# A change to a kernel

A Trainium2 kernel in raw Bass. Each change is traced through the code before it is run; then its result is given, and at the end why.

## The inputs

From the reference program:

~~~python
D_MODEL = 1024
BATCH = 1
SEQ = 512
DEPTH = 2
HEAD_DIM = 64
A_HEADS = 8
A_KV_HEADS = 2
B_GROUPS = ((128, 1), (512, 4), (2048, 16))
B_HEADS_PER_GROUP = 4
B_HEADS = len(B_GROUPS) * B_HEADS_PER_GROUP
GRID_W = 64
ROPE_THETA = 10000.0
Q_BLOCK = 128
N_EXPERTS = 16
N_GROUPS = 4
EXPERTS_PER_GROUP = N_EXPERTS // N_GROUPS
TOP_K = 2
D_EXPERT = 256
LN_EPS = 1e-5
RMS_EPS = 1e-6
DN_ALPHA = (2.0 * DEPTH) ** 0.25
DN_BETA = (8.0 * DEPTH) ** -0.25
A_Q = A_HEADS * HEAD_DIM
A_KV = A_KV_HEADS * HEAD_DIM
B_W = B_HEADS * HEAD_DIM
B_OUT = B_HEADS_PER_GROUP * HEAD_DIM
N_IN = A_Q + 2 * A_KV + 3 * B_W + 2 * D_MODEL
IN_SPLITS = (A_Q, A_Q + A_KV, A_Q + 2 * A_KV, A_Q + 2 * A_KV + B_W,
             A_Q + 2 * A_KV + 2 * B_W, A_Q + 2 * A_KV + 3 * B_W)
EPS = 1e-6
D_FF = 4 * D_MODEL
N_EVEN = (DEPTH + 1) // 2
N_ODD = DEPTH // 2
CHUNK = 128
BLOCK_Q = 128
REL_BUCKETS = 32
REL_MAX_DIST = 128
N_BIAS_HEADS = 8
SSD_D_INNER = D_MODEL
SSD_HEAD_DIM = 64
SSD_GROUPS = 4
def setup_inputs(seed=0):
    out = dict(first_inputs(seed))
    for name, value in second_inputs(seed + 1).items():
        if name != "x":
            out[name + "_2"] = value
    return out
def setup_inputs(seed=0):
    import zlib
    import numpy as np
    out = dict(_drawn_inputs(seed))
    spreads = {}
    factors = {'b_ada': 3.191,
     'q_norm_g': 8.0,
     'k_norm_g': 21.918,
     'router_bias': 2.669,
     'e_conv_b_2': 5.899,
     'e_D_2': 16.072,
     'o_sinks_2': 8.0}
    for name, (base, spread) in spreads.items():
        noise = np.random.default_rng([zlib.crc32(name.encode()), seed]).standard_normal(out[name].shape)
        drawn = base * np.exp(spread * noise) if base else spread * noise
        out[name] = jnp.asarray(drawn.astype(out[name].dtype))
    for name, factor in factors.items():
        out[name] = (out[name] * factor).astype(out[name].dtype)
    return out
~~~

## The kernel

This version passes the check below. Parts that the changes do not touch are left out, as marked.

~~~python
import itertools
import math
from contextlib import ExitStack, contextmanager
import numpy as np
import concourse.bass as bass
from concourse import mybir
F32 = mybir.dt.float32
F32R = mybir.dt.float32r
ALU = mybir.AluOpType
ACT = mybir.ActivationFunctionType
AX = mybir.AxisListType.X
P = 128
S = 512
NT = S // P
D = 1024
KD = D // P
# ... lines 17 to 23 left out
N_EXP, EPG, D_EXP = 16, 4, 256
SIDE = 128
BLOCKS = (2 * S + N_EXP * (P - 1)) // P
# ... lines 27 to 30 left out
HALF = 2048
# ... lines 32 to 34 left out
BIAS_W = 640
# ... lines 36 to 47 left out
def stage(nc, names):
    nc.reset_free_semaphores(sorted(nc.free_semaphores))
    with ExitStack() as c:
        sems = [c.enter_context(nc.semaphore(fresh(n))) for n in names.split()]
# ... lines 52 to 55 left out
        nc.multi_engine_barrier(nc.engines, sems_to_clear=range(nums[0], nums[-1] + 1))
def bcast(ap, axis, n):
    u = ap.unsqueeze(axis)
    return u.to_broadcast([n if i == axis else d for i, d in enumerate(u.shape)])
def chain(pe, out, lhs, rhs, ks, first=True, last=True):
    for i, k in enumerate(ks):
        mm = pe.matmul(out, lhs(k), rhs(k), start=first and i == 0, stop=last and i == len(ks) - 1)
# ... lines 63 to 73 left out
class Weights:
# ... lines 75 to 77 left out
        self.landed, (self.high, self.low, self.read) = sems[0:2], sems[2:5]
# ... lines 79 to 86 left out
    def split_high(self, act, u, i, dmas, words=HALF):
        act.wait_ge(self.landed[i], dmas)
        act.wait_ge(self.read, 2 * u + i + 1)
        self.k.nc.scalar.copy(self.k.parts[0][:, i, 0:words], self.k.ring[:, i, 0:words]).then_inc(self.high, 1)
    def start_low(self, pool):
        pool.nop().then_inc(self.low, 2)
    def split_low(self, pool, u, i, words=HALF):
        pool.wait_ge(self.high, 2 * u + i + 1)
        self.k.nc.gpsimd.tensor_tensor(self.k.parts[1][:, i, 0:words], self.k.ring[:, i, 0:words],
                                       self.k.parts[0][:, i, 0:words].bitcast(F32), ALU.subtract).then_inc(self.low, 1)
# ... lines 97 to 105 left out
    def low_ready(self, pe, u, i):
        pe.wait_ge(self.low, 2 * u + i + 3)
# ... lines 108 to 111 left out
    def part(self, a, i, kt, n):
        return self.k.parts[a][:, i, 0:kt * n].rearrange("p (k n) -> p k n", k=kt)
def pair_of(nc, c, name, shape, side=None):
    return tuple(c.enter_context(nc.sbuf_tensor(fresh(name + e), shape, F32R, side=side)) for e in ("_hi", "_lo"))
def constants():
# ... lines 117 to 151 left out
    hot = np.zeros((33, BIAS_W), f)
# ... lines 153 to 170 left out
class Core:
    def __init__(self, nc, c, A, K):
        self.nc, self.A, self.K = nc, A, K
        sb = lambda n, s: c.enter_context(nc.sbuf_tensor(fresh(n), s, F32))
        self.x = sb("x_res", [P, NT, D])
        self.ring = sb("ring", [P, 2, HALF])
        self.parts = tuple(c.enter_context(nc.sbuf_tensor(n, [P, 2, HALF], F32R)) for n in ("w_hi", "w_lo"))
        self.ident = sb("ident_sb", [P, P])
        self.mod = sb("mod", [P, 48])
        self.cond = sb("cond", [P, 2, KD])
        self.ps = c.enter_context(nc.psum_tensor("ps", [P, 8, 512], F32))
# ... lines 182 to 191 left out
        self.scratch = nc.dram_tensor("scratch", [4 * S * D], F32, kind="Internal").ap()
# ... lines 193 to 204 left out
    for part, others in ((0, (0, 1)), (1, (0,))):
# ... lines 206 to 213 left out
def feature_unit(k, pe, W, hT, u, b, before=None):
# ... lines 215 to 228 left out
def start_up(k, x_source, w, b):
    nc, A = k.nc, k.A
    with ExitStack() as c:
        craw = c.enter_context(nc.sbuf_tensor(fresh("craw"), [P, 2, KD], F32))
        slots = c.enter_context(nc.sbuf_tensor(fresh("first_slots"), [P, 4, KD, 512], F32))
        acc = c.enter_context(nc.sbuf_tensor(fresh("first_acc"), [P, 4, 512], F32))
        H = 8
        hot, rel = c.enter_context(nc.sbuf_tensor(fresh("hot"), [33, BIAS_W], F32)), c.enter_context(nc.sbuf_tensor(fresh("rel"), [33, H], F32))
# ... lines 237 to 298 left out
class SideColumns:
    NAMES = "cols0_landed cols1_landed cols_sum cols_step"
    COUNT = 12
    def __init__(self, k, c, sems, which, width):
        self.k, self.which, self.width = k, which, width
        self.landed, (self.sum, self.step) = sems[0:2], sems[2:4]
        self.slots = c.enter_context(k.nc.sbuf_tensor(fresh("cols_slots"), [P, 2, KD, width], F32))
        self.acc = c.enter_context(k.nc.sbuf_tensor(fresh("cols_acc"), [P, self.COUNT * width], F32))
# ... lines 307 to 311 left out
    def work(self, dve, s, i, round_, at):
        V, slot, acc, cond = self.k.nc.vector, self.slots[:, i], self.acc[:, bass.ds(at, self.width)], self.k.cond[:, self.which, :]
# ... lines 314 to 319 left out
class Handover:
    NAMES = ("row_landed rows_made row_out tile_done y_out half_sq y_sum y_root x_added x_sq x_root in_made turned high_out low_out "
             "gate_out hand_step")
    def __init__(self, k, c, sems, y, out, xn, junk, sums=None, gains=None, rows=None, whole=False, late_rows=None):
        sb = lambda name, s: c.enter_context(k.nc.sbuf_tensor(fresh(name), s, F32))
        self.k, self.y, self.out, self.xn, self.junk, self.sums, self.gains, self.whole = k, y, out, xn, junk, sums, gains, whole
# ... lines 326 to 335 left out
        ps = self.k.ps
# ... lines 337 to 406 left out
    def high(self, act, t):
# ... lines 408 to 419 left out
        V, y, x = self.k.nc.vector, self.y[:, t, :], self.k.x[:, t, :]
# ... lines 421 to 424 left out
    def modulate(self, dve, t, link):
        V, xn = self.k.nc.vector, self.xn[:, t % 2, :]
# ... lines 427 to 447 left out
def by_tile(k, pe, W, u, hand, src, kt):
    half = kt // 2
    wv = [[W.part(a, i, half, 512) for a in range(2)] for i in range(2)]
    def part(t, i):
        for a, others in ((0, (0, 1)), (1, (0,))):
            (W.low_ready if a else W.high_ready)(pe, u, i)
            for q in range(half):
                for o in others:
                    mm = pe.matmul(k.ps[:, 4 + t, :], src[o][:, half * i + q, t * P:(t + 1) * P], wv[i][a][:, q, :],
                                   start=i == 0 and a == 0 and q == 0 and o == 0, stop=i == 1 and a == 1 and q == half - 1)
        return mm
# ... lines 459 to 556 left out
class Heads:
    NAMES = "start_done gated sq_made ms_made rooted y_made turned high_out low_out head_step"
    def __init__(self, k, c, sems, src, out, nh, before=None, after=None, column=None, row=None, squares=None):
        sb = lambda name, s: c.enter_context(k.nc.sbuf_tensor(fresh(name), s, F32))
        self.k, self.src, self.out, self.nh, self.before, self.after, self.column, self.row = k, src, out, nh, before, after, column, row
# ... lines 562 to 593 left out
        V, y, m = self.k.nc.vector, self.src[:, t, :], self.ms[:, t, :]
# ... lines 595 to 599 left out
        ins = V.tensor_tensor(self.per_head(y), self.per_head(y), bcast(m, 2, D // self.nh), ALU.mult)
# ... lines 601 to 613 left out
    def high(self, act, t):
# ... lines 615 to 621 left out
    def low(self, dve, t):
        dve.wait_ge(self.high_out, t + 1)
        V, cols = self.k.nc.vector, slice(t * P, (t + 1) * P)
        lo, hi = self.out[1][:, :, cols], self.out[0][:, :, cols].bitcast(F32)
# ... lines 626 to 629 left out
def norm_projection(k, w, y, first, heads, ahead, next_ahead, hand_of=None):
    nc = k.nc
    half = KD // 2
    with ExitStack() as c:
# ... lines 634 to 638 left out
        y_done, row_in = sems[15:17]
        hand, mod = hand_of(c, sems[17:]) if hand_of is not None else (None, None)
        row = None
        if hand is not None:
            y_done = hand.y_out
# ... lines 644 to 678 left out
        def _(pe):
            pe.nop().then_inc(W.read, 2)
            wv = [[W.part(a, i, half, 512) for a in range(2)] for i in range(2)]
            def part(t, i):
                pe.wait_ge(H.high_out, t + 1)
                W.high_ready(pe, 0, i)
                for a, o in ((0, 0), (0, 1), (1, 0)):
                    if o:
                        pe.wait_ge(H.low_out, t + 1)
                    if a:
                        W.low_ready(pe, 0, i)
                    for q in range(half):
                        mm = pe.matmul(k.ps[:, t, :], out[o][:, half * i + q, t * P:(t + 1) * P], wv[i][a][:, q, :],
                                       start=i == 0 and a == 0 and o == 0 and q == 0, stop=i == 1 and a == 1 and q == half - 1)
                return mm
# ... lines 694 to 805 left out
class SidePieces:
# ... lines 807 to 809 left out
    def __init__(self, k, c, sems, which, src, dst, slots=4):
        self.n = slots
        self.k, self.which, self.src, self.dst = k, which, src, dst
        self.landed, self.stored, (self.used, self.step) = sems[0:4], sems[4:6], sems[6:8]
        self.slots = c.enter_context(k.nc.sbuf_tensor(fresh("pieces"), [P, self.n, self.ROWS, self.WIDTH], F32))
        self.acc = c.enter_context(k.nc.sbuf_tensor(fresh("piece_sums"), [P, 2, self.WIDTH], F32))
# ... lines 816 to 824 left out
    def work(self, dve, j):
        V, (s, r) = self.k.nc.vector, divmod(j, self.EACH)
        slot, acc, cond = self.slots[:, j % self.n], self.acc[:, s % 2, :], self.k.cond[:, self.which(s), :]
# ... lines 828 to 849 left out
        sb = lambda n_, s: c.enter_context(k.nc.sbuf_tensor(fresh(n_), s, F32))
# ... lines 851 to 879 left out
        V, k, n, nr, bcol, out = self.k.nc.vector, self.k, self.n, self.nr, self.bcol, self.out
# ... lines 881 to 892 left out
        sb = lambda n, s, t=F32: c.enter_context(k.nc.sbuf_tensor(fresh(n), s, t))
        self.k = k
        self.wr, self.wp = sb("wr", [P, KD, N_EXP]), pair_of(k.nc, c, "wr", [P, KD, N_EXP])
        self.rb, self.before = sb("rb", [P, N_EXP]), sb("before_sb", [P, 4, 4])
# ... lines 897 to 908 left out
        V = self.k.nc.vector
# ... lines 910 to 917 left out
def norm_to_hT(k, out, rms, eps, scale, shift, affine=None, store=None, src=None, mod=None, router=None, ahead=None, reload=None):
# ... lines 919 to 922 left out
    with ExitStack() as c:
        sb = lambda n, s: c.enter_context(nc.sbuf_tensor(fresh(n), s, F32))
        xn = k.ring[:].rearrange("p b n -> p (b n)").rearrange("p (t d) -> p t d", t=NT)
# ... lines 926 to 959 left out
        def _(dve):
# ... lines 961 to 1014 left out
            for q in range(KD):
                dve.wait_ge(high_out, q + 1)
                hi, lo = out[0][:, q, :].bitcast(F32), out[1][:, q, :]
# ... lines 1018 to 1105 left out
    U = len(plan)
# ... lines 1107 to 1109 left out
        sb = lambda n, s: c.enter_context(nc.sbuf_tensor(fresh(n), s, F32))
# ... lines 1111 to 1271 left out
def order_v0(k, v0c, v0):
    n = BG * (HD + 1)
    back = k.scratch[0:S * n]
# ... lines 1275 to 1291 left out
def attention(k, groups, loads=(), space=None, late=(), ahead=None, warm=12, round_at=None):
    nc = k.nc
    with ExitStack() as c:
        sb = lambda n, s: c.enter_context(nc.sbuf_tensor(fresh(n), s, F32))
# ... lines 1296 to 1366 left out
        def _(act):
# ... lines 1368 to 1391 left out
            for i in range(N + 1):
# ... lines 1393 to 1398 left out
                if v >= 0 and by_act[v]:
# ... lines 1400 to 1402 left out
                    nc.scalar.copy(pT[v % 2], k.ps[:, 2 + v % 2, :]).then_inc(t_act, 1)
# ... lines 1404 to 1462 left out
def branches(k, w_in, wa, wb, wo, hT, T, tail_of, sums, b, g1, g2, ahead, w_side):
# ... lines 1464 to 1468 left out
    with ExitStack() as c:
        sb = lambda n, s: c.enter_context(nc.sbuf_tensor(fresh(n), s, F32))
# ... lines 1471 to 1476 left out
        (block, *sems, gate_out, moved, rows_landed, rows_done, rows_out, f_in, f_done, ob_done, t_done, o_high, o_low,
# ... lines 1478 to 1484 left out
        U = [T["U0"][:], T["U12"][:, :, 0], T["U12"][:, :, 1]]
# ... lines 1486 to 1525 left out
        def _(act):
            def split(u, i):
                W.split_high(act, u, i, 16 * (u + 1) if u < 4 else 64 + 32 * (u - 3), 1536 if u >= 4 else HALF)
            def transposed_high(q):
                act.wait_ge(t_done, q + 1)
                nc.scalar.copy(oT[0][:, q, :], k.ps[:, q % 4, :]).then_inc(o_high, 1)
            act.nop().then_inc(W.high, 1)
# ... lines 1533 to 1548 left out
            for h in range(4):
                for m in (2 * h, 2 * h + 1):
                    act.wait_ge(pair_sum, m + 1)
                    nc.scalar.copy(mT[0][:, m, :], tmp[:, 0, m % 2, :]).then_inc(m_high, 1)
# ... lines 1553 to 1558 left out
        def _(pe):
# ... lines 1560 to 1569 left out
            def heads_a(i):
# ... lines 1571 to 1573 left out
                for q in range(4):
                    for t in range(NT):
                        mm = pe.transpose(k.ps[:, q, t * P:(t + 1) * P], T["oa"][:, t, q * P:(q + 1) * P], k.ident[:])
                    mm.then_inc(t_done, 1)
# ... lines 1578 to 1586 left out
            for q in range(2):
# ... lines 1588 to 1590 left out
                mm.then_inc(t_done, 1)
# ... lines 1592 to 1608 left out
        def _(dve):
# ... lines 1610 to 1651 left out
            def low_of(q):
                dve.wait_ge(o_high, q + 1)
                V.tensor_tensor(oT[1][:, q, :], k.ps[:, q % 4, :], oT[0][:, q, :].bitcast(F32), ALU.subtract).then_inc(o_low, 1)
# ... lines 1655 to 1661 left out
            def merge_low(m):
                dve.wait_ge(m_high, m + 1)
                V.tensor_tensor(mT[1][:, m, :], tmp[:, 0, m % 2, :], mT[0][:, m, :].bitcast(F32), ALU.subtract).then_inc(merged, 1)
# ... lines 1665 to 1680 left out
def out_projection(k, hT, wo, g1, affine, scale, shift, router, early, ahead):
    nc = k.nc
    with ExitStack() as c:
        sb = lambda n, s: c.enter_context(nc.sbuf_tensor(fresh(n), s, F32))
        more = pair_of(nc, c, "w_out_more", [P, 2, HALF])
        gb, xn, exact, tmp = sb("gb", [P, 2, D]), sb("x_normed", [P, 2, D]), sb("modulated", [P, 2, D]), sb("tmp_o", [P, 2, 512])
# ... lines 1687 to 1695 left out
        part = lambda n, a, i: (k.parts, more)[n][a][:, i, :]
# ... lines 1697 to 1714 left out
        def _(pe):
            def product_of(t, n):
                o = k.ps[:, 2 * t + n, :]
                w = [[part(n, a, i).rearrange("p (k n) -> p k n", k=4) for i in range(2)] for a in range(2)]
                for i in range(2):
                    pe.wait_ge(high, 2 * n + i + 1)
# ... lines 1721 to 1754 left out
        def _(act):
            def split_high(n, i):
                if n:
                    act.wait_ge(landed[i], 16)
                else:
                    act.wait_ge(k.ahead[i], ahead)
                nc.scalar.copy(part(n, 0, i), raw(n, i)).then_inc(high, 1)
# ... lines 1762 to 1770 left out
            def modulate(t):
# ... lines 1772 to 1780 left out
                nc.scalar.copy(hT[0][:, :, tile(t)], u).then_inc(high_out, 1)
            act.nop().then_inc(high, 1)
# ... lines 1783 to 1796 left out
        def _(dve):
            link = Link(dve, step)
            V = nc.vector
            def split_low(n, i):
                dve.wait_ge(high, 2 * n + i + 1)
                V.tensor_tensor(part(n, 1, i), raw(n, i), part(n, 0, i).bitcast(F32), ALU.subtract).then_inc(low, 1)
# ... lines 1803 to 1830 left out
            def low_part(t):
                if t in by_scalar:
                    dve.wait_ge(high_out, by_scalar.index(t) + 1)
                V.tensor_tensor(hT[1][:, :, tile(t)], in_blocks(t), hT[0][:, :, tile(t)].bitcast(F32), ALU.subtract).then_inc(low_out, 1)
# ... lines 1835 to 1873 left out
class BlockUnits:
# ... lines 1875 to 1880 left out
        self.place = {u: s for s, u in enumerate(self.order)}
    def read(self, kind, b):
        return self.place[kind, b] + 1
    def slot(self, s):
        return s % RAW
    def turn(self, s):
        return (s - RAW) // RAW + 1
    def previous(self, s):
# ... lines 1889 to 1895 stand in the diff
        self.k, self.wg, self.wu = k, wg, wu
        self.raw_sep, self.yb, self.xb = sb("raw_sep", [P, 2, HALF]), sb("y_block", [P, 2, D]), sb("x_block", [P, 2, D])
        self.units = BlockUnits()
    def first(self, s):
        return self.raw_sep[:, s, :] if s < 2 else (self.xb, self.yb)[s - 2][:].rearrange("p b n -> p (b n)")
# ... lines 1901 to 1905 left out
def moe(k, l, hT, wg, wu, wd, grow, router, early):
    nc = k.nc
    G = N_EXP // EPG
    U = BlockUnits()
    with ExitStack() as c:
# ... lines 1911 to 1917 stand in the diff
        sel = sb("sel_r", [P, NT * G, EPG])
        gt, eq = sb("gt_r", [P, NT * G, EPG, EPG]), sb("eq_r", [P, NT * G, EPG, EPG])
        top = sb("top_r", [P, NT * G, EPG])
        grp, gm, den = sb("grp_r", [P, NT, G]), sb("gm_r", [P, NT, G]), sb("den_r", [P, NT])
        nb, start, shift = sb("nb_r", [P, N_EXP]), sb("start_r", [P, N_EXP]), sb("shift_r", [P, N_EXP])
        slot = sb("slot_r", [P, NT, N_EXP])
        pick, total = sb("pick_r", [P, 2, NT]), sb("total_r", [P, NT])
        rows = sb("rows_r", [P, 2, NT], mybir.dt.int32)
        of_f, of = sb("of_f", [P, BLOCKS - N_EXP]), sb("of_r", [P, BLOCKS - N_EXP], mybir.dt.int32)
# ... lines 1927 to 1933 stand in the diff
        raw = lambda s: early.first(s) if s < RAW else raw_sep[:, U.slot(s), :] if U.slot(s) < 2 else k.ring[:, U.slot(s) - 2, :]
        def part(a, s):
            q = s % PARTS
            if q < 2:
# ... lines 1938 to 1951 stand in the diff
        NB = BLOCKS
        def low_ready(eng, s):
            eng.wait_ge(low_dve, s + 1)
        @block.sync
        def _(sp):
            expert = {b: b for b in range(N_EXP)}
            def x_rows(b):
                if b >= DIRECT + 2:
                    sp.wait_ge(t_done, b - 1)
                sp.dma_start(xb[:, b % 2, :], k.slots_x[b * P:(b + 1) * P, :]).then_inc(x_landed[b % 2], 16)
            for s, (kind, b) in enumerate(U.order):
                if s < RAW:
                    continue
                if s == RAW + 2:
                    sp.wait_ge(scattered, 128 * l + 128)
                    low_ready(sp, 2)
                    x_rows(DIRECT)
                    x_rows(DIRECT + 1)
                    sp.wait_ge(of_done, 1)
                if U.previous(s) is not None:
                    low_ready(sp, U.previous(s))
                if kind == "A" and N_EXP <= b + 1 < NB:
                    n = b + 1 - N_EXP
                    expert[b + 1] = bass.ds(sp.value_load(of[0:1, n:n + 1], min_val=0, max_val=N_EXP - 1), 1)
                e, dst, done = expert[b] if b >= N_EXP else slice(b, b + 1), raw(s), raw_landed[U.slot(s)]
                if kind == "C":
# ... lines 1978 to 1985 left out
        def _(pool):
            pool.wait_ge(rows_done, 1)
            for t in range(NT):
                pool.wait_ge(x_rows_out, t + 1)
                for i in range(2):
                    nc.gpsimd.indirect_dma_start(k.slots_x, bass.IndirectOffsetOnAxis(rows[:, i, t:t + 1], 0), xn[:, t, :], None).then_inc(scattered, 16)
            low_ready(pool, len(U.order) - 1)
            for i in range(2):
                pool.wait_ge(y_stored[i], 16 * ((NB + 1 - i) // 2))
# ... lines 1995 to 1999 left out
        def _(pe):
# ... lines 2001 to 2008 left out
            def rows_back(t):
                if t >= 2:
                    pe.wait_ge(x_rows_out, t - 1)
                for q in range(KD):
# ... lines 2013 to 2015 left out
                    if q == KD - 1:
                        mm.then_inc(back, 1)
# ... lines 2018 to 2029 left out
                mm = pe.matmul(k.ps[:, 3, (r + 1) * N_EXP:NT * N_EXP], ones[:], bcast(m[:, r, :], 1, NT - 1 - r), start=False, stop=r == NT - 2)
            mm.then_inc(ranked, 1)
# ... lines 2032 to 2050 stand in the diff
            def gate_up(b, kind, first, last):
                s, o = U.place[kind, b], k.ps[:, b % 2, :]
                pe.wait_ge(high, s + 1)
                for q in range(4):
                    for a in range(2):
                        mm = pe.matmul(o, xT[b % 2][a][:, q + (4 if last else 0), :], gu(0, s, q), start=first and q == 0 and a == 0, stop=False)
                low_ready(pe, s)
# ... lines 2058 to 2103 stand in the diff
                if s < RAW:
                    act.wait_ge(k.first_units, 128 * l + 128)
                else:
                    act.wait_ge(raw_landed[U.slot(s)], 32 * U.turn(s))
                if s >= PARTS:
                    act.wait_ge(unit_read, s - PARTS + 1)
                nc.scalar.copy(part(0, s), raw(s)).then_inc(high, 1)
            def features_high(b):
# ... lines 2112 to 2118 stand in the diff
            nc.scalar.activation(sT[:], k.ps[0:N_EXP, 0, :], ACT.Sigmoid).then_inc(score, 1)
            split_high(0)
            row_tile(0)
            split_high(1)
            row_tile(1)
            split_high(2)
# ... lines 2125 to 2145 stand in the diff
                if b + 1 < NB and U.place["B", b + 1] >= RAW:
                    split_high(U.place["B", b + 1])
                if NB - NT - 2 <= b < NB - 2:
                    x = k.x[:, b - (NB - NT - 2), :]
# ... lines 2150 to 2159 stand in the diff
        def _(dve):
            link = Link(dve, step)
            V = nc.vector
            V.tensor_copy(ident_r[:], k.ident[:]).then_inc(ident_done, 1)
            V.tensor_scalar(ones[:], k.ident[:], 0.0, 1.0, ALU.mult, ALU.add).then_inc(ones_done, 1)
# ... lines 2165 to 2168 left out
            def split_low(s):
                dve.wait_ge(high, s + 1)
                if s >= PARTS:
                    dve.wait_ge(unit_read, s - PARTS + 1)
                V.tensor_tensor(part(1, s), raw(s), part(0, s).bitcast(F32), ALU.subtract).then_inc(low_dve, 1)
# ... lines 2174 to 2202 left out
            link(V.scalar_tensor_tensor(shift[:], start[:], float(P), to_overflow, ALU.mult, ALU.add))
            link(V.tensor_scalar(slot[:], rank, P + 0.5, None, ALU.is_gt))
            link(V.tensor_tensor(slot[:], slot[:], bcast(shift[:], 1, NT), ALU.mult))
            link(V.tensor_tensor(slot[:], slot[:], rank, ALU.add))
            link(V.tensor_tensor(slot[:], slot[:], bcast(first_row, 1, NT), ALU.add))
            link(V.tensor_tensor(slot[:], slot[:], mask, ALU.mult))
            link(V.tensor_reduce(pick[:, 1, :], slot[:], AX, ALU.max))
# ... lines 2210 to 2218 stand in the diff
            link(V.tensor_tensor(fit, bcast(nb[0:1], 1, NO), bcast(overflow[0:1], 2, N_EXP), ALU.is_le))
            link(V.tensor_reduce(of_f[0:1], fit, AX, ALU.add))
            link(V.tensor_scalar(of_f[0:1], of_f[0:1], N_EXP - 1.0, None, ALU.min))
            V.tensor_copy(of[0:1], of_f[0:1]).then_inc(of_done, 1)
            link(V.tensor_tensor(slot[:], slot[:], bcast(pick[:, 1, :], 2, N_EXP), ALU.is_equal))
            link(V.tensor_tensor(slot[:], slot[:], mask, ALU.mult))
            link(V.tensor_tensor(mask, mask, slot[:], ALU.subtract))
            link(V.tensor_tensor(slot[:], slot[:], sc[:], ALU.mult))
            link(V.tensor_tensor(mask, mask, sc[:], ALU.mult))
            link(V.tensor_reduce(wts[:, 1, :], slot[:], AX, ALU.add))
            link(V.tensor_reduce(wts[:, 0, :], mask, AX, ALU.add))
# ... lines 2230 to 2262 stand in the diff
                    split_low(U.place["C", b])
                    dve.wait_ge(sg_done, b + 1)
# ... lines 2265 to 2270 stand in the diff
                dve.wait_ge(got[t], 32 * l + 32)
                for i in range(2):
                    src = k.ring[:, t // 2, (t % 2) * D:(t % 2 + 1) * D] if i == 0 else raw_sep[:, t // 2, (t % 2) * D:(t % 2 + 1) * D]
                    link(V.scalar_tensor_tensor(k.x[:, t, :], src, wts[:, i, t:t + 1], k.x[:, t, :], ALU.mult, ALU.add))
def first_layer(k, l, last_store):
    nc, A = k.nc, k.A
# ... lines 2277 to 2280 left out
        sb = lambda n, s: c.enter_context(nc.sbuf_tensor(fresh(n), s, F32))
# ... lines 2282 to 2454 left out
def conv_projection(k, w, hT, xbc, z, T, side_of, ahead):
    nc, A = k.nc, k.A
    plan = [(3072, SSD_HEADS, "few")] + [(1024 + 512 * s, 512, "xbc") for s in range(4)] + [(512 * s, 512, "z") for s in range(2)]
    U = len(plan)
    until = (2, 4, 6, 8, 10, 11, 12)
    pieces = [range(a, b) for a, b in zip((0,) + until, until)]
    with ExitStack() as c:
        sb = lambda n, s: c.enter_context(nc.sbuf_tensor(fresh(n), s, F32))
# ... lines 2463 to 2467 left out
        (block, *sems, free_act, free_dve, in_landed, par_landed, small_t, dt_out, taps_out, first_tap, conv_done, silu_done, t_done, t_out,
# ... lines 2469 to 2504 left out
        def _(pe):
            def small_ones(i):
# ... lines 2507 to 2512 left out
                pe.transpose(k.ps[:, 2, 0:80], raw[:], k.ident[0:80, 0:80]).then_inc(small_t, 1)
# ... lines 2514 to 2524 left out
            def token_major(bank, q0):
                for q in range(q0, q0 + 4):
                    for t in range(NT):
                        mm = pe.transpose(k.ps[:, bank + q - q0, t * P:(t + 1) * P], xbc[:, q, 3 + t * P:3 + (t + 1) * P], k.ident[:])
                    mm.then_inc(t_done, 1)
# ... lines 2530 to 2564 left out
        def _(act):
# ... lines 2566 to 2572 left out
            def token_major(bank, q0):
                for q in range(q0, q0 + 4):
                    act.wait_ge(t_done, q + 1)
                    dst = T["xh"][:, :, q * P:(q + 1) * P] if q < 8 else T["Bt"][:, :, q - 8, :]
                    nc.scalar.copy(dst, k.ps[:, bank + q - q0, :].rearrange("p (t n) -> p t n", t=NT)).then_inc(t_out, 1)
# ... lines 2578 to 2591 left out
            for u in range(1, U + 1):
# ... lines 2593 to 2600 left out
                if u == 2:
                    act.wait_ge(small_t, 1)
                    nc.scalar.copy(dt[:], k.ps[:, 1, 0:NT * SSD_HEADS].rearrange("p (t h) -> p t h", t=NT)).then_inc(dt_out, 1)
# ... lines 2604 to 2634 left out
        def _(dve):
# ... lines 2636 to 2659 left out
            def sums_to_factors():
# ... lines 2661 to 2666 left out
                V.tensor_tensor(dte[:], etot[:], cs[:], ALU.subtract).then_inc(sums_out, 1)
# ... lines 2668 to 2699 left out
def mlp(k, w1, w2, hT, y, ahead, side_of=None, mod=None, next_ahead=None, store=None):
    nc = k.nc
    with ExitStack() as c:
# ... lines 2703 to 2707 left out
        C = 4
        sb = lambda name, s: c.enter_context(nc.sbuf_tensor(fresh(name), s, F32))
        side = SideColumns(k, c, sems[22:], 1, 256) if side_of is not None else None
        xn, junk = sb("x_normed", [P, 2, D]), sb("squares", [P, 2, 512])
        gains = side.slots[:].rearrange("p a b n -> p (a b n)")[:, 0:2 * D].rearrange("p (a d) -> p a d", a=2) if side is not None else None
        hand = Handover(k, c, sems[5:22], y, hT if side is not None else None, xn, junk, side.acc[:] if side is not None else None, gains)
        @block.sync
        def _(sp):
# ... lines 2716 to 2731 left out
            if side is not None:
                sp.wait_ge(W.low, 8 * C + 2)
# ... lines 2734 to 2740 left out
        def _(act):
            act.nop().then_inc(W.high, 2)
# ... lines 2743 to 2837 left out
        sb = lambda n, s: c.enter_context(nc.sbuf_tensor(fresh(n), s, F32))
# ... lines 2839 to 2845 left out
        (block, front, seg_done, dec_done, m_done, back, y_out, x_made, xd_done, aged, st_done, skip_done, step) = c.enter_context(stage(
            nc, "front seg_done dec_done m_done back y_out x_made xd_done aged st_done skip_done step"))
# ... lines 2848 to 2977 left out
        sb = lambda n, s: c.enter_context(nc.sbuf_tensor(fresh(n), s, F32))
# ... lines 2979 to 3086 left out
    nc, A = k.nc, k.A
# ... lines 3088 to 3106 left out
        sb = lambda n, s: c.enter_context(nc.sbuf_tensor(fresh(n), s, F32))
# ... lines 3108 to 3126 left out
def retention(k, T, y, next_ahead, ahead):
    nc = k.nc
    H = RET_HEADS
    with ExitStack() as c:
        sb = lambda n, s: c.enter_context(nc.sbuf_tensor(fresh(n), s, F32))
# ... lines 3132 to 3134 left out
        block, in_landed, front, s_done, back, y_out, st_done, step = c.enter_context(
# ... lines 3136 to 3194 left out
    nc, A = k.nc, k.A
# ... lines 3196 to 3198 left out
    U = len(plan)
# ... lines 3200 to 3202 left out
        sb = lambda n, s: c.enter_context(nc.sbuf_tensor(fresh(n), s, F32))
# ... lines 3204 to 3362 left out
    nc, A = k.nc, k.A
# ... lines 3364 to 3366 left out
        sb = lambda n, s: m.enter_context(nc.sbuf_tensor(fresh(n), s, F32))
# ... lines 3368 to 3408 left out
    nc, A = k.nc, k.A
    mid = k.scratch[2 * S * D:3 * S * D]
    with ExitStack() as c:
        sb = lambda n, s: c.enter_context(nc.sbuf_tensor(fresh(n), s, F32))
# ... lines 3413 to 3471 left out
~~~

## The check

Each version is built for the chip and then run in the instruction-level simulator with its race detector on. The run must end, and the outputs must be finite and agree with the reference within bounds. A version can fail by a data race, a semaphore race, a deadlock, NaN or inf, wrong values, a read of memory that it has not written, or a refusal by the build. The simulator fills memory that was never written with NaN and refuses most reads of bytes that still belong to an earlier tile.

## Change 1, to the kernel above

~~~diff
--- before.py
+++ after.py
@@ -1889,7 +1889,7 @@
         return None if s in (6, 7) else s - RAW
     def halves(self, s):
         return self.order[s][1], slice(0, 4) if self.order[s][0] == "A" else slice(4, 8)
-RAW, PARTS, DIRECT = 4, 6, 2
+RAW, PARTS, DIRECT = 4, 6, 1
 class ExpertBuffers:
     def __init__(self, k, c, wg, wu):
         sb = lambda n, s: c.enter_context(k.nc.sbuf_tensor(fresh(n), s, F32))
@@ -1911,7 +1911,7 @@
         sb = lambda n, s, t=F32: c.enter_context(nc.sbuf_tensor(fresh(n), s, t))
         rb, before, first_of, tri = router.rb, router.before, router.first_of, router.tri
         more_rows, overflow, first_row, to_overflow, place = (router.steps[:, a:b] for a, b in ((0, 3), (3, 10), (10, 26), (26, 42), (42, 42 + P)))
-        hot = sb("hot_r", [P, DIRECT, NT, P])
+        hot = sb("hot_r", [P, NT, P])
         ones, tri_r, ident_r = (sb(n, [P, P], F32R) for n in ("ones_r", "tri_r", "ident_r"))
         chosen = sb("chosen_r", [P, NT * N_EXP], F32R)
         sc, sT = sb("sc_r", [P, NT, N_EXP]), sb("sT_r", [N_EXP, S])
@@ -1927,7 +1927,8 @@
         wts = sb("wts_r", [P, 2, NT])
         xb, yb, raw_sep = early.xb, early.yb, early.raw_sep
         xT = [pair_of(nc, c, "xT", [P, KD, P]) for _ in range(2)]
-        sg, act_t = sb("sg", [P, 2, D_EXP]), sb("act_t", [P, 2, D_EXP])
+        sg_act = sb("sg_act", [P, 4, D_EXP])
+        sg, act_t, picked = sg_act[:, 0:2, :], sg_act[:, 2:4, :], sg_act[:].rearrange("p b n -> p (b n)")
         aT = [pair_of(nc, c, "aT", [P, 2, P]) for _ in range(2)]
         more = pair_of(nc, c, "w_more", [P, 2, HALF])
         xn = k.ring[:].rearrange("p b n -> p (b n)").rearrange("p (t d) -> p t d", t=NT)
@@ -1938,14 +1939,13 @@
                 return k.parts[a][:, q, :]
             return more[a][:, q - 2, :] if q < 4 else hT[a][:, 4 * (q - 4):4 * (q - 3), :].rearrange("p k n -> p (k n)")
         features = lambda ap: ap[:].rearrange("p (b q) n -> p b (q n)", b=2)
-        x_bank = lambda b: 5 if b == 1 else 2
         back_banks = lambda t: k.ps[:, 5:7, :] if t % 2 == 0 else k.ps[:, 0:2, :]
         gu = lambda a, s, kk: part(a, s).rearrange("p (g k n) -> p g k n", g=2, k=4)[:, :, kk, :]
         (block, ones_done, ident_done, score, score_t, mask_done, ranked, rows_done, of_done,
-         raw0, raw1, raw2, raw3, x0_landed, x1_landed, high, low_dve, unit_read, t_done, xh_done, xs_done, back, x_rows_out, hot_done, x_scaled,
+         raw0, raw1, raw2, raw3, x0_landed, x1_landed, high, low_dve, unit_read, t_done, xh_done, xs_done, back, x_rows_out, hot_done, pick_done, picked_out, x_scaled,
          sg_done, act_done, at_done, ah_done, al_done, y_done, y0_stored, y1_stored, step) = c.enter_context(
             stage(nc, "ones_done ident_done score score_t mask_done ranked rows_done of_done "
-                      "raw0 raw1 raw2 raw3 x0_landed x1_landed high low_dve unit_read t_done xh_done xs_done back x_rows_out hot_done x_scaled "
+                      "raw0 raw1 raw2 raw3 x0_landed x1_landed high low_dve unit_read t_done xh_done xs_done back x_rows_out hot_done pick_done picked_out x_scaled "
                       "sg_done act_done at_done ah_done al_done y_done y0_stored y1_stored step"))
         raw_landed, x_landed, y_stored = (raw0, raw1, raw2, raw3), (x0_landed, x1_landed), (y0_stored, y1_stored)
         scattered, *got = k.row_moves
@@ -2032,19 +2032,20 @@
             rows_back(2)
             rows_back(3)
             keep_busy(6)
-            def pick_features(b):
-                if b == 0:
-                    pe.wait_ge(hot_done, 1)
-                    pe.wait_ge(x_rows_out, NT)
-                for q in range(KD):
-                    o = k.ps[:, x_bank(b) + q // 4, (q % 4) * P:(q % 4 + 1) * P]
+            def pick_rows():
+                pe.wait_ge(hot_done, 1)
+                for n in range(2):
                     for t in range(NT):
-                        mm = pe.matmul(o, xn[:, t, :].rearrange("p (f k) -> p k f", k=KD)[:, q, :], hot[:, b, t, :], start=t == 0, stop=t == NT - 1)
-                mm.then_inc(t_done, 1)
+                        pe.wait_ge(x_rows_out, max(t + 1, 3))
+                        mm = pe.matmul(k.ps[:, 5 + n, :], hot[:, t, :], xn[:, t, n * 512:(n + 1) * 512], start=t == 0, stop=t == NT - 1)
+                mm.then_inc(pick_done, 1)
             def to_features(b):
-                pe.wait_ge(x_landed[b % 2], 16 * ((b - DIRECT) // 2) + 16)
-                pe.wait_ge(xs_done, b)
-                v = xb[:, b % 2, :].rearrange("p (f k) -> p k f", k=KD)
+                if b < DIRECT:
+                    pe.wait_ge(picked_out, 1)
+                else:
+                    pe.wait_ge(x_landed[b % 2], 16 * ((b - DIRECT) // 2) + 16)
+                    pe.wait_ge(xs_done, b)
+                v = (picked if b < DIRECT else xb[:, b % 2, :]).rearrange("p (f k) -> p k f", k=KD)
                 for q in range(KD):
                     mm = pe.transpose(k.ps[:, 2 + q // 4, (q % 4) * P:(q % 4 + 1) * P], v[:, q, :], k.ident[:])
                 mm.then_inc(t_done, 1)
@@ -2058,46 +2059,57 @@
                 for q in range(4):
                     mm = pe.matmul(o, xT[b % 2][0][:, q + (4 if last else 0), :], gu(1, s, q), start=False, stop=last and q == 3)
                 return mm
-            for b in range(DIRECT):
-                pick_features(b)
-            for b in range(NB + 1):
-                v = b - 1
-                if DIRECT <= b < NB - 1:
+            def act_back(v):
+                pe.wait_ge(act_done, v + 1)
+                if v >= 1:
+                    pe.wait_ge(al_done, v)
+                av = act_t[:, v % 2, :].rearrange("p (n f) -> p f n", f=2)
+                for f in range(2):
+                    mm = pe.transpose(k.ps[:, 4, (2 * (v % 2) + f) * P:(2 * (v % 2) + f + 1) * P], av[:, f, :], k.ident[:])
+                mm.then_inc(at_done, 1)
+            def down(v):
+                s = U.place["C", v]
+                pe.wait_ge(ah_done, v + 1)
+                pe.wait_ge(al_done, v + 1)
+                pe.wait_ge(high, s + 1)
+                if v >= 1:
+                    pe.wait_ge(y_done, v)
+                w = [part(a, s).rearrange("p (f n) -> p f n", f=2) for a in range(2)]
+                for n in range(2):
+                    for f in range(2):
+                        for a in range(2):
+                            pe.matmul(k.ps[:, 5 + n, :], aT[v % 2][a][:, f, :], w[0][:, f, n * 512:(n + 1) * 512], start=f == 0 and a == 0, stop=False)
+                low_ready(pe, s)
+                for n in range(2):
+                    for f in range(2):
+                        mm = pe.matmul(k.ps[:, 5 + n, :], aT[v % 2][0][:, f, :], w[1][:, f, n * 512:(n + 1) * 512], start=False, stop=f == 1)
+                mm.then_inc(unit_read, 1)
+            def first_half(b):
+                pe.wait_ge(xs_done, b + 1)
+                if b >= 2:
+                    pe.wait_ge(act_done, b - 1)
+                gate_up(b, "A", True, False).then_inc(unit_read, 1)
+            def second_half(b):
+                gate_up(b, "B", False, True).then_inc(unit_read, 1)
+            pick_rows()
+            to_features(0)
+            first_half(0)
+            second_half(0)
+            act_back(0)
+            to_features(1)
+            first_half(1)
+            second_half(1)
+            to_features(2)
+            down(0)
+            for b in range(2, NB + 1):
+                if b < NB - 1:
                     to_features(b + 1)
                 if b < NB:
-                    pe.wait_ge(xs_done, b + 1)
-                    if b >= 2:
-                        pe.wait_ge(act_done, b - 1)
-                    gate_up(b, "A", True, False).then_inc(unit_read, 1)
-                if v >= 0:
-                    pe.wait_ge(act_done, v + 1)
-                    if v >= 1:
-                        pe.wait_ge(al_done, v)
-                    av = act_t[:, v % 2, :].rearrange("p (n f) -> p f n", f=2)
-                    for f in range(2):
-                        mm = pe.transpose(k.ps[:, 4, (2 * (v % 2) + f) * P:(2 * (v % 2) + f + 1) * P], av[:, f, :], k.ident[:])
-                    mm.then_inc(at_done, 1)
+                    first_half(b)
+                act_back(b - 1)
                 if b < NB:
-                    gate_up(b, "B", False, True).then_inc(unit_read, 1)
-                if b == DIRECT - 1:
-                    to_features(b + 1)
-                if v >= 0:
-                    s = U.place["C", v]
-                    pe.wait_ge(ah_done, v + 1)
-                    pe.wait_ge(al_done, v + 1)
-                    pe.wait_ge(high, s + 1)
-                    if v >= 1:
-                        pe.wait_ge(y_done, v)
-                    w = [part(a, s).rearrange("p (f n) -> p f n", f=2) for a in range(2)]
-                    for n in range(2):
-                        for f in range(2):
-                            for a in range(2):
-                                pe.matmul(k.ps[:, 5 + n, :], aT[v % 2][a][:, f, :], w[0][:, f, n * 512:(n + 1) * 512], start=f == 0 and a == 0, stop=False)
-                    low_ready(pe, s)
-                    for n in range(2):
-                        for f in range(2):
-                            mm = pe.matmul(k.ps[:, 5 + n, :], aT[v % 2][0][:, f, :], w[1][:, f, n * 512:(n + 1) * 512], start=False, stop=f == 1)
-                    mm.then_inc(unit_read, 1)
+                    second_half(b)
+                down(b - 1)
         @block.scalar
         def _(act):
             def split_high(s):
@@ -2112,7 +2124,7 @@
                 act.wait_ge(t_done, b + 1)
                 if b >= 2:
                     act.wait_ge(unit_read, U.read("B", b - 2))
-                nc.scalar.copy(features(xT[b % 2][0]), k.ps[:, x_bank(b):x_bank(b) + 2, :]).then_inc(xh_done, 1)
+                nc.scalar.copy(features(xT[b % 2][0]), k.ps[:, 2:4, :]).then_inc(xh_done, 1)
             def row_tile(t):
                 act.wait_ge(back, t + 1)
                 nc.scalar.copy(xn[:, t, :].rearrange("p (b n) -> p b n", b=2), back_banks(t)).then_inc(x_rows_out, 1)
@@ -2125,21 +2137,22 @@
             row_tile(2)
             split_high(3)
             row_tile(3)
-            for b in range(DIRECT):
-                features_high(b)
+            act.wait_ge(pick_done, 1)
+            nc.scalar.copy(picked.rearrange("p (b n) -> p b n", b=2), k.ps[:, 5:7, :]).then_inc(picked_out, 1)
+            features_high(0)
             for b in range(NB + 1):
                 v = b - 1
-                if DIRECT <= b < NB - 1:
+                if 2 <= b < NB - 1:
                     features_high(b + 1)
-                if b + 1 < NB and U.place["A", b + 1] >= RAW:
+                if 2 <= b and b + 1 < NB:
                     split_high(U.place["A", b + 1])
                 if v >= 0:
                     act.wait_ge(at_done, v + 1)
                     if v >= 2:
                         act.wait_ge(unit_read, U.read("C", v - 2))
                     nc.scalar.copy(aT[v % 2][0][:].rearrange("p f n -> p (f n)"), k.ps[:, 4, 256 * (v % 2):256 * (v % 2 + 1)]).then_inc(ah_done, 1)
-                if b == DIRECT - 1:
-                    features_high(b + 1)
+                if b == 1:
+                    features_high(1)
                 if b >= 2:
                     act.wait_ge(y_done, b - 1)
                     act.dma_start(k.slots_y[(b - 2) * P:(b - 1) * P, :], yb[:, b % 2, :]).then_inc(y_stored[b % 2], 16)
@@ -2150,10 +2163,14 @@
                     nc.scalar.activation(x, x, ACT.Identity, scale=ALPHA).then_inc(x_scaled, 1)
                 if b < NB:
                     split_high(U.place["C", b])
+                    if b == 0:
+                        split_high(U.place["A", 2])
                     act.wait_ge(unit_read, U.read("B", b))
                     if b >= 2:
                         act.wait_ge(act_done, b - 1)
                     nc.scalar.activation(sg[:, b % 2, :], k.ps[:, b % 2, 0:D_EXP], ACT.Silu).then_inc(sg_done, 1)
+                if b == 1:
+                    features_high(2)
             act.wait_ge(y_done, NB)
             act.dma_start(k.slots_y[(NB - 1) * P:NB * P, :], yb[:, (NB - 1) % 2, :]).then_inc(y_stored[(NB - 1) % 2], 16)
         @block.vector
@@ -2210,9 +2227,7 @@
             link(V.tensor_reduce(total[:], slot[:], AX, ALU.add))
             link(V.tensor_tensor(pick[:, 0, :], total[:], pick[:, 1, :], ALU.subtract))
             V.tensor_scalar(rows[:], pick[:], -1.0, None, ALU.add).then_inc(rows_done, 1)
-            for b in range(DIRECT):
-                ins = V.scalar_tensor_tensor(hot[:, b], bcast(slot[:, :, b], 2, P), -float(P * b), bcast(place, 1, NT), ALU.add, ALU.is_equal)
-            ins.then_inc(hot_done, 1)
+            V.tensor_tensor(hot[:], bcast(slot[:, :, 0], 2, P), bcast(place, 1, NT), ALU.is_equal).then_inc(hot_done, 1)
             NO = NB - N_EXP
             link(V.tensor_tensor(nb[:], nb[:], start[:], ALU.add))
             fit = eq[0:1].rearrange("p a b c -> p (a b c)")[:, 0:NO * N_EXP].rearrange("p (b e) -> p b e", e=N_EXP)
@@ -2230,33 +2245,32 @@
             def split_x(b):
                 dve.wait_ge(xh_done, b + 1)
                 hi, lo = xT[b % 2]
-                V.tensor_tensor(features(lo), k.ps[:, x_bank(b):x_bank(b) + 2, :], features(hi).bitcast(F32), ALU.subtract).then_inc(xs_done, 1)
+                V.tensor_tensor(features(lo), k.ps[:, 2:4, :], features(hi).bitcast(F32), ALU.subtract).then_inc(xs_done, 1)
             def scaled_rows(v):
                 dve.wait_ge(unit_read, U.read("C", v))
                 if v >= 2:
                     dve.wait_ge(y_stored[v % 2], 16 * (v // 2))
                 V.tensor_tensor(yb[:, v % 2, :].rearrange("p (b n) -> p b n", b=2), k.ps[:, 5:7, :], grow[:].rearrange("p (b n) -> p b n", b=2),
                                 ALU.mult).then_inc(y_done, 1)
-            split_low(0)
-            split_low(1)
-            for b in range(DIRECT):
-                split_x(b)
-            split_low(2)
+            for s in range(3):
+                split_low(s)
+            split_x(0)
             split_low(3)
             for b in range(NB + 1):
                 v = b - 1
                 if b >= 2:
                     scaled_rows(b - 2)
-                if DIRECT <= b < NB - 1:
+                if 2 <= b < NB - 1:
                     split_x(b + 1)
-                if b + 1 < NB and U.place["A", b + 1] >= RAW:
+                if 2 <= b and b + 1 < NB:
                     split_low(U.place["A", b + 1])
                 if v >= 0:
                     dve.wait_ge(ah_done, v + 1)
                     hi, lo = (aT[v % 2][a][:].rearrange("p f n -> p (f n)") for a in range(2))
                     V.tensor_tensor(lo, k.ps[:, 4, 256 * (v % 2):256 * (v % 2 + 1)], hi.bitcast(F32), ALU.subtract).then_inc(al_done, 1)
-                if b == DIRECT - 1:
-                    split_x(b + 1)
+                if b == 1:
+                    split_x(1)
+                    split_low(U.place["A", 2])
                 if b + 1 < NB and U.place["B", b + 1] >= RAW:
                     split_low(U.place["B", b + 1])
                 if b < NB:
@@ -2265,6 +2279,8 @@
                     if b >= 2:
                         dve.wait_ge(at_done, b - 1)
                     V.tensor_tensor(act_t[:, b % 2, :], k.ps[:, b % 2, D_EXP:2 * D_EXP], sg[:, b % 2, :], ALU.mult).then_inc(act_done, 1)
+                if b == 1:
+                    split_x(2)
             scaled_rows(NB - 1)
             dve.wait_ge(x_scaled, NT)
             for t in range(NT):
~~~

### Trace

1. Hunks in order.
 - `DIRECT` 2 to 1.
 - `hot` goes from [P, 2, NT, P] to [P, NT, P].
 - `sg` and `act_t` become halves of `sg_act`, and `picked` covers all of it.
 - `x_bank` goes; `pick_done` and `picked_out` join both name lists.
 - PE: `pick_rows` writes banks 5 and 6, `to_features(0)` reads `picked`, and the block loop is split and reordered.
 - ACT: copies banks 5:7 to `picked`; `features_high(1)` and `(2)` move, and the split of A2 moves to b=0.
 - DVE: `hot` is one `tensor_tensor`; the opening order becomes `split_low(0..2)`, `split_x(0)`, `split_low(3)`; `split_x(1)` and `(2)` move.

2. Are the `hot` values and shapes right? For b=0 the old constant was `-float(P * b)` = 0, so plain equality of `slot[:, :, 0]` with `place` is the same test. Both broadcasts are [128, 4, 128], in SBUF. The product uses `hot[:, t, :]` (128 tokens by 128 slots) as stationary and `xn[:, t, n*512:...]` as moving, giving [128 slots, 512], one bank for each n. `start=t == 0` opens each bank once. The result is token-major rows, which the transposes then turn into features. Shapes and values hold, and both operands are F32.

3. Are banks 5 and 6 free for `pick_rows`? `rows_back(2)` filled 5:7 and `row_tile(2)` reads them. The first matmul waits `x_rows_out` for max(1, 3) = 3, so that read is over. At t=3 the wait is 4, covering tile 3 and banks 0:2 before `gate_up(0)`. ACT reads 5:7 after `pick_done`, and `down(0)` follows the PE's own `picked_out` wait. These closures are by printed waits.

4. Banks 2 and 3 for `to_features(0)`: bank 3 held the ranks. `picked_out` follows `pick_done`, which follows `hot_done`, issued on DVE after the `rank` uses printed. Later `to_features(b)` waits `xs_done` at b, so b=1 waits 1 and b=2 waits 2. These cover the DVE read and, through `xh_done`, the ACT read.

5. Does `picked` collide with `sg` or `act_t`? ACT writes it before `picked_out`; PE reads it until `t_done` = 1. `features_high(0)` waits `t_done` 1 on ACT before the first Silu writes `sg[:, 0]`. DVE writes `act_t[:, 0]` only after `sg_done` 1. Ordered.

6. `unit_read` order on PE: A0, B0, A1, B1, C0 from `down(0)`, then for b=2 A2, B2, C1, and so on to C of NB-1. ACT `high` order: units 0 to 3, C0, A2 (b=0), B2, C1 (b=1), A3, B3, C2. The old code gave the same order. DVE `low_dve`: 0 to 3, C0 (b=0), A2, B2, C1 (b=1). All three agree, with A2 as unit 5 and B2 as unit 6.

7. Could the prologue stop? ACT at b=0 splits units 4 and 5, both below PARTS, then waits for B0. PE does A0 and B0 with `xs_done` 1 and `low_dve` 2. DVE makes `act_done` 1; PE transposes; ACT copies `aT` and then takes `features_high(1)`. PE `to_features(1)` waits `x_landed[1]` 16, from `x_rows(1)`. `split_x(1)` gives `xs_done` 2, and A1 and B1 run. `split_high(6)` and `(7)` need `unit_read` 1 and 2, both met. `to_features(2)` waits `x_landed[0]` 16, then `features_high(2)` and `split_x(2)` follow at the end of b=1. `to_features(3)` waits `x_landed[1]` at 16·1+16 = 32, `xs_done` 3. No cycle appears in the printed lines.

8. `xb` reuse: `x_rows(1)` and `x_rows(2)` overwrite `xb`, which held raw unit 2. `low_ready(sp, 2)` means `low_dve` 3, and `split_low(2)` had waited `high` 3, so both readers are done. A later `x_rows(b)` waits `t_done` b-1, which is the end of `to_features(b-2)`: `t_done` 2 for b=3. The calls for later blocks are in left-out lines. Whether empty rows of block 1 in `k.slots_x` were filled earlier is also in left-out lines.

9. Who protects `xn`? `xn` is a view of `k.ring`. `raw(s)` for `U.slot(s)` 2 and 3 is `k.ring[:, 0]` and `k.ring[:, 1]`, so units 6 and 7 are loaded over tiles 0,1 and 2,3. `previous` returns None for 6 and 7, so no wait on a previous unit is made there. At s = RAW + 2 = 6, SP waits `scattered` 128·l+128, `low_dve` 3 and `of_done` 1. Do these imply that `pick_rows` has finished reading `xn`?
 - `scattered`: Pool waits `rows_done` and `x_rows_out`, and its DMAs only read `xn` themselves. Nothing there waits for PE's pick.
 - `of_done`: set by DVE after `hot`, with no wait for PE between them.
 - `low_dve` 3: in the old DVE order `split_low(0)`, `split_low(1)`, `split_x(0)`, `split_x(1)`, `split_low(2)`, the third increment came after `xh_done` 2, hence `t_done` 2, hence both `pick_features` calls. In the new order `split_low(2)` precedes `split_x(0)`. It waits `high` 3 only, and ACT's `split_high(2)` precedes `row_tile(2)` and the `pick_done` wait.

10. Follow it. After `hot_done`, PE starts eight F32 matmuls of 512 columns; the n=1 half reads `xn[:, 0, 512:1024]` late. Meanwhile SP may pass all three waits and issue B2's DMA into `k.ring[:, 0]`. The two `x_rows` DMAs in front carry no wait for b=1 and 2, and sharing the SP queue with them orders nothing against PE. The `value_load` branch is only for kind A. The Trainium skill ("DMA: Bandwidth & Descriptors") says that completion semaphores are the ordering a kernel author has, and no semaphore of the pick reaches SP here. The same hole holds for unit 7 over tiles 2 and 3. Lines 1978-1985 are left out; no printed wait closes it.

11. Rest of the tail: at b = NB, PE does `act_back(NB-1)` and `down(NB-1)`; ACT and DVE skip features for b ≥ NB-1, leaving `xs_done` = NB. `act_t[:, b%2]` is rewritten after `at_done` b-1. Bank 4 is guarded by `al_done` v. All of these close.

12. Weighing: values, banks, counts and progress hold. The fault met first is the unordered write by SP's DMA for unit 6 into `k.ring[:, 0]` against the PE reads of `xn` in `pick_rows`, since moving `split_low(2)` ahead of `split_x(0)` removed the only printed chain. Wrong values could follow on some schedules, but the race detector should report the pair first. The forecast is a data race.

Verdict before the run: it fails with a data race (chance of passing: 12 in 100).

### Result

The version failed with a data race.

~~~text
RaceCondition: Single-core race (core 0)
WRITE(ring_1) without proper synchronization with prior op READ(ring_1) which is PE instruction #2179, but this WRITE is only synchronized with PE instructions through #2172. The current op is SDMA packets on HWDGE queue of SP (qSPDynamicHW) engines 0,1,2,3,4,5,6,7,8,9,10,11,12,13,14,15 (#160 on engine 0).
Prior Instruction I-5407 :  PE Matmult wait:S[x_rows_out_260]>=3 out=[dt.float32@ps_set+2560:[[4096, 128], [1, 512]]] in=[dt.float32@ring_1_set:[[4096, 128], [1, 512]], dt.float32@hot_r_204_set:[[512, 128], [1, 128]]] start_tensor_calc=True stop_tensor_calc=False tile_size=(128, 128) tile_position=(0, 0) 
Current Instruction I-4913 :  SP DMACopy wait:S[of_done_246]>=1 out=[dt.float32@ring_1_set:[[4096, 128], [1, 1024]]] in=[dt.float32@in_w_exp_gate_dram_set+525312:[[2048, 128], [1, 1024]]] queue=qSPDynamicHW mode=Copy oob_is_err=True cce_op=AluOpType.bypass single_packet=False ant_dge_precooked=True  update:S[raw2_249]+=16
~~~

## Trying a fix

Step 9 found this fault. The late read `I-5407` is the `t=0`, `n=1` matmul of `pick_rows` on `ring_1`; SP's `I-4913`, counted in `raw2_249`, is unit 6's load after `of_done_246`. SP needs `pick_done`, which also covers unit 7.

~~~diff
--- before.py
+++ after.py
@@ -1969,4 +1969,5 @@
                     x_rows(DIRECT + 1)
                     sp.wait_ge(of_done, 1)
+                    sp.wait_ge(pick_done, 1)
                 if U.previous(s) is not None:
                     low_ready(sp, U.previous(s))
~~~

`pick_done` is raised by the last pick matmul, and PE matmuls complete in order, so all reads of `xn` precede both ring loads. The pick needs `hot_done` and four `x_rows_out`, none of which needs unit 6; units 4 and 5 are issued before the wait, so no cycle appears. What remains is the left-out part of the SP loop, where later `x_rows` calls meet `DIRECT = 1`, and the unseen contents of block 1. A pass is likely. Chance of passing: 87 in 100.

The patched version passed the check.

The run confirms that the wait on `pick_done` closes the reported race; the patched version was not run on a chip. The try calls `I-5407` the "`t=0`, `n=1` matmul", but `ps_set+2560` is 5·512, bank 5, so `n` is 0. The patch cures the fault: both ring loads now come after the last pick matmul, and the rest of the change stays. Moving `split_x(0)` back before `split_low(2)` would also order them, untested.

## Why change 1 failed

The rule is from the Trainium skill's page "Trainium Architecture — The Big Picture": the engines run in parallel and synchronize only through semaphores. Before the change `low_dve` 3 carried the order, because DVE ran `split_x(b)` for both direct blocks before `split_low(2)`. A chip could load weights over rows that PE still has to read, so it could be harmed (not run).

The trace in hindsight. The forecast was right. Steps 9 and 10 decided it: step 9 compared what `low_dve` 3 implied in the old and new DVE orders, and step 10 followed SP to the load of unit 6. Step 10 dwelt on the n = 1 half, while the reported read is already the n = 0, t = 0 matmul. The sentence it cites from the DMA page is about one DMA that depends on another, not about a DMA after a PE read; its conclusion that no semaphore of the pick reaches SP holds without it. Its doubt about the left-out SP lines is settled for unit 6, whose DMA lacks the ordering; unit 7 over tiles 2 and 3 was not reported separately. The left-out points of step 8, later `x_rows` calls and empty rows of block 1, raised no failure in the patched version, which keeps those lines. Step 4 argues bank 3 but leaves the earlier users of bank 2 unnamed.

To carry over. When a change reorders increments of a shared counter such as `low_dve`, recheck each wait on it for what it protected indirectly, especially a DMA into a buffer that has a second view such as `xn` over `k.ring`.
